# A change to a kernel

A Trainium2 kernel in Tile. Each change is traced through the code before it is run; then its result is given, and at the end why.

## The inputs

From the reference program:

~~~python
D_MODEL = 1024
BATCH = 1
SEQ = 1024
DEPTH = 1
DEC_BATCH = 8
DEC_SEQ = 1
PAST_LEN = 1024
PAGE_SIZE = 128
N_MEM = 256
NSA_HEADS = 8
NSA_KV_HEADS = 2
NSA_GROUP = NSA_HEADS // NSA_KV_HEADS
HEAD_DIM = 64
CMP_BLOCK = 32
CMP_STRIDE = 16
SEL_BLOCK = 64
SEL_TOP = 16
WINDOW = 512
Q_BLOCK = 128
N_KV_SLOTS = 4
FORCE_BONUS = 1e4
GLA_HEADS = 4
GLA_DK = 64
GLA_DV = 128
GLA_GATE_RANK = 16
GLA_GATE_TAU = 16.0
GLA_CHUNK = 64
X_HEADS = 4
X_HEAD_DIM = 128
N_BUCKETS = 32
MAX_DISTANCE = 128
D_FF = 2816
CONV_W = 3
N_BRANCH = 3
EPS = 1e-6
NEG_INF = -1e30
TINY = 1e-30
NSA_QW = NSA_HEADS * HEAD_DIM
NSA_KVW = 6 * NSA_KV_HEADS * HEAD_DIM
NSA_GW = 3 * NSA_HEADS
GLA_KW = GLA_HEADS * GLA_DK
GLA_VW = GLA_HEADS * GLA_DV
X_W = X_HEADS * X_HEAD_DIM
IN_SIZES = (NSA_QW, NSA_KVW, NSA_GW, GLA_KW, GLA_KW, GLA_VW, GLA_GATE_RANK, GLA_VW, X_W, N_BRANCH * D_MODEL)
D_IN = sum(IN_SIZES)
kernel_name = 'nsa_gla_memory_hybrid_step'
~~~

The reference program's inputs, by name, type and shape:

~~~text
x_prompt: float32 [1, 1024, 1024]
x_sample: float32 [8, 1, 1024]
cache_kv: float32 [80, 128, 4, 2, 64]
cache_win: float32 [8, 512, 2, 2, 64]
state_gla: float32 [8, 4, 64, 128]
state_conv: float32 [8, 2, 2816]
cache_mem: float32 [8, 256, 2, 4, 128]
page_table: int32 [8, 8]
mem_prompt: float32 [1, 256, 1024]
g_mix: float32 [1024]
w_in: float32 [1024, 6440]
g_nsa_q: float32 [64]
g_nsa_k: float32 [3, 64]
cmp_k_pe: float32 [32, 64]
cmp_k_w1: float32 [32, 64, 64]
cmp_k_w2: float32 [64, 64]
cmp_v_pe: float32 [32, 64]
cmp_v_w1: float32 [32, 64, 64]
cmp_v_w2: float32 [64, 64]
rel_bias: float32 [32, 8]
w_gla_gate: float32 [16, 256]
b_gla_gate: float32 [256]
g_gla_o: float32 [128]
g_mem: float32 [1024]
w_mem_kv: float32 [1024, 1024]
g_x_q: float32 [128]
g_x_k: float32 [128]
w_nsa_out: float32 [512, 1024]
w_gla_out: float32 [512, 1024]
w_x_out: float32 [512, 1024]
w_o: float32 [1024, 1024]
g_ffn: float32 [1024]
w_up: float32 [1024, 5632]
conv_w: float32 [3, 2816]
conv_b: float32 [2816]
w_down: float32 [2816, 1024]
~~~

## The kernel

This version passes the check below. Parts that the changes do not touch are left out, as marked.

~~~python
from contextlib import ExitStack
import numpy as np
import concourse.bass as bass
import concourse.tile as tile
from concourse import mybir
FT = mybir.dt.float32
FR = mybir.dt.float32r
I32 = mybir.dt.int32
AF = mybir.ActivationFunctionType
OP = mybir.AluOpType
AX = mybir.AxisListType
PSUM = bass.MemoryType.PSUM
DRAM = bass.MemoryType.DRAM
P = 128
D = 1024
S = 1024
NB = 8
NT = S + NB
# ... lines 19 to 31 stand in the diff
FT_N = FF // P
XS = 128 ** -0.5
C_Q, C_KV, C_G, C_GQ, C_GK, C_GV, C_LR, C_R, C_XQ, C_M = (
    0, 512, 1280, 1304, 1560, 1816, 2328, 2344, 2856, 3368)
SW = 1602
W_SEL, W_WIN, W_CMP = 0, 1025, 1538
def _bucket(rel):
    n = np.maximum(rel, 0)
    nf = np.maximum(n, 1).astype(np.float32)
    large = 16 + (np.log(nf / np.float32(16)) / np.float32(np.log(8.0)) * np.float32(16)).astype(np.int32)
    return np.where(n < 16, n, np.minimum(large, 31))
def _onehot(rel, ok):
    rel = np.asarray(rel).reshape(-1)
    ok = np.broadcast_to(np.asarray(ok).reshape(-1), rel.shape)
    m = np.zeros((33, rel.size), np.float32)
    m[np.where(ok, _bucket(rel), 32), np.arange(rel.size)] = 1.0
    return m
def _const_tables():
    f = {}
    p = np.arange(P)
    f["id"] = np.eye(P)
    f["mhalf"] = np.full((P, 64), -0.5)
    f["edge"] = np.where(p[None, :] > p[:, None], 0.0, NEG)
    f["glam"] = (p[:, None] <= p[None, :])
    f["gm"] = (p[:, None] // 4 == p[None, :] // 4)
    f["ohb"] = np.zeros((P, P))
# ... lines 58 to 61 left out
    f["xd"] = np.broadcast_to(np.eye(NB, 32).reshape(1, -1), (P, NB * 32))
    f["m2"] = np.stack([(p % 32) // 8 == 0, (p % 32) // 8 == 1], 1)
    f["hm"] = (p[:, None] % 8 == np.arange(8)[None, :])
    j = np.arange(17)
    f["blk"] = np.broadcast_to(j, (P, 17))
    f["forced"] = np.broadcast_to(np.where((j == 0) | (j >= 15), 1e4, 0.0), (P, 17))
    c = np.arange(P)
    ov = (c[:, None] * 16 < j[None, :] * 64 + 64) & (c[:, None] * 16 + 32 > j[None, :] * 64)
    f["ovl"] = ov & (c < 63)[:, None]
    f["s4"] = (p[:, None] % 32 == np.arange(32)[None, :])
    f["vc"] = (p >= 31)[:, None]
    f["mod8"] = (p % 8)[:, None]
    f["one"] = np.ones((P, 1))
    off, cols = {}, 0
    for k, a in f.items():
        off[k] = (cols, a.shape[1])
        cols += a.shape[1]
    big = np.concatenate([np.asarray(a, np.float32) for a in f.values()], 1)
    jj, cc = np.meshgrid(np.arange(16), np.arange(64), indexing="ij")
    sel = _onehot(1024 - (16 * cc + jj), True)
    j8, c8 = np.meshgrid(np.arange(8), np.arange(64), indexing="ij")
    wi = 8 * c8 + j8
    win = _onehot(512 - wi, wi > 0)
    cmp_ = _onehot(993 - 16 * np.arange(64), np.arange(64) < 63)
    new = _onehot(np.zeros(1, np.int64), True)
    dec = np.concatenate([sel, new, win, new, cmp_], 1)
    assert dec.shape[1] == SW
    p0, k = np.meshgrid(np.arange(16), np.arange(127), indexing="ij")
    rel = p0 + 977 - 16 * k
    cx = _onehot(rel, rel >= 0)
    rel = 255 - np.arange(383)
    near = _onehot(rel, rel >= 0)
    far = _onehot(np.full(1, 200), True)
    assert (_bucket(np.arange(113, 2000)) == 31).all()
    oh = np.concatenate([dec, cx, near, far], 1)
    return big, off, oh
_BIG, _OFF, _OH = _const_tables()
O_CX, O_NEAR, O_FAR = SW, SW + 2032, SW + 2032 + 383
# ... lines 100 to 122 stand in the diff
    wp = ctx.enter_context(pool("wp"))
    dp = ctx.enter_context(tc.tile_pool(name="dp", bufs=1, space=DRAM))
    pd = ctx.enter_context(tc.tile_pool(name="pd", bufs=2, space=PSUM))
    pt = ctx.enter_context(tc.tile_pool(name="pt", bufs=2, space=PSUM))
    ps = ctx.enter_context(tc.tile_pool(name="ps", bufs=3, space=PSUM))
    po = ctx.enter_context(tc.tile_pool(name="po", bufs=1, space=PSUM))
    def bank_d():
        return pd.tile([P, 512], FT, name="bd")
    def bank_t():
        return pt.tile([P, 512], FT, name="bt")
# ... lines 133 to 136 left out
    cb = cp.tile([P, _BIG.shape[1]], FT, name="cb")
# ... lines 138 to 142 left out
    def tr(out, in_):
        k, m = in_.shape
        if m > 64:
            PE.transpose(out, in_, ident[:k, :k])
        else:
            PE.matmul(out, in_, ident[:k, :k], start=True, stop=True)
# ... lines 149 to 155 left out
    def pcopy(out, in_):
        G.tensor_scalar(out, in_, 1.0, 0.0, op0=OP.mult, op1=OP.add)
    def rstd_of(pl, ss, n, dim):
        v = pl.tile([P, n], FT, name=f"rv{n}", bufs=2)
        r = pl.tile([P, n], FT, name=f"rr{n}", bufs=2)
        k = ss.shape[0]
        V.tensor_scalar(v[:k], ss, 1.0 / dim, EPS, op0=OP.mult, op1=OP.add)
        G.tensor_tensor(r[:k], v[:k], C("mhalf")[:k, :n], op=OP.pow)
# ... lines 164 to 166 left out
        V.tensor_tensor(lo, src, hi.bitcast(FT), op=OP.subtract)
    def weights(kt, fill):
        raw = wp.tile([P, 1024], FT, name="wraw", bufs=3)
        hi = wp.tile([P, 1024], FR, name="whi", bufs=2)
        lo = wp.tile([P, 1024], FR, name="wlo", bufs=2)
        fill(raw.rearrange("p (k m) -> p k m", m=P)[:, :kt])
# ... lines 173 to 175 left out
    def mm3(out, w, ah, al, kt):
        n, last = 0, 3 * kt - 1
        for k in range(kt):
            for a, b in ((w[0], ah), (w[0], al), (w[1], ah)):
                PE.matmul(out, a[:, k], b(k), start=n == 0, stop=n == last)
                n += 1
    def dense(kt, fill, ah, al, evac, chunks=(0, 1, 2), bank=None):
        w = weights(kt, fill)
# ... lines 184 to 189 left out
    def dense_cm(jobs, ah, al):
        ws = [weights(8, fill) for fill, _ in jobs]
        for c, (c0, c1) in enumerate(CHS):
            for w, (_, evac) in zip(ws, jobs):
# ... lines 194 to 199 left out
    def bcast(pl, name, ap, n):
        t = pl.tile([P, n], FT, name=name)
        SY.dma_start(t, bass.AP(tensor=ap.tensor, offset=ap.offset, ap=[[0, P], [1, n]]))
        return t
    def norm_block(pl, xt, k, gb, hi, lo, t0):
# ... lines 205 to 210 left out
        for h in range(2):
# ... lines 212 to 215 left out
            split(hi[:, 4 * h:4 * h + 4, t0:t0 + k], lo[:, 4 * h:4 * h + 4, t0:t0 + k], bv)
# ... lines 217 to 243 left out
    o_rows_s = A["rows_s"].rearrange("b t s k d -> (b t) (s k d)")
    o_win = A["win_p"].rearrange("b t s k d -> (b t) (s k d)")
    o_win_s = A["win_s"].rearrange("b t s k d -> b t (s k d)")
    o_mem = A["mem_kv_p"].rearrange("b (i p) s h d -> (b i) p (s h d)", p=P)
    w_in = A["w_in"].rearrange("(k p) m -> p k m", p=P)
    hctx = ExitStack()
    hp = hctx.enter_context(pool("hp"))
    h_hi = hp.tile([P, 8, NT], FR, name="h_hi")
    h_lo = hp.tile([P, 8, NT], FR, name="h_lo")
    w1 = hp.tile([P, 2, 8, 2, 64], FT, name="w1")
# ... lines 254 to 259 stand in the diff
        def silu2(o, b):
            SC.activation(o, b, AF.Tanh, scale=0.5)
            V.scalar_tensor_tensor(o, o, 1.0, b, op0=OP.add, op1=OP.mult)
        jobs = []
        row = 0
        for c0, n, fn in ((C_XQ, 4, raw_copy()), (C_GQ, 2, raw_copy(0.125)), (C_GK, 2, raw_copy()),
                          (C_GV, 4, raw_copy()), (C_R, 4, silu2)):
            for i in range(n):
                jobs.append((c0 + i * P, d_z, row, fn))
                row += 1
        for i in [br * 8 + m for br in (2, 1, 0) for m in range(8)]:
            jobs.append((C_M + i * P, d_g, i, lambda o, x: SC.activation(o, x, AF.Tanh, scale=0.5)))
        ws = weights(8, colfill(A["w_in"], jobs[0][0]))
        for n, (c0, dst, row, fn) in enumerate(jobs):
            w = ws
            for c, (t0, t1) in enumerate(CHS):
# ... lines 276 to 294 stand in the diff
    with pool("xp") as xp:
        gmix = bcast(xp, "gmix", A["g_mix"], D)
        for i in range(9):
            xt = xp.tile([P, D], FT, name="xt", bufs=3)
            k = P if i < 8 else NB
            SY.dma_start(xt[:k], xsrc[i] if i < 8 else xdec)
            norm_block(xp, xt, k, gmix, h_hi, h_lo, i * P)
    SY.dma_start(cb[:, 192:], A["big"][:, 192:])
    SY.dma_start(gqb, bass.AP(tensor=A["g_nsa_q"].tensor, offset=0, ap=[[0, P], [1, 64]]))
    V.tensor_scalar(gqb, gqb, 0.125, None, op0=OP.mult)
    SY.dma_start(gkb, bass.AP(tensor=A["g_nsa_k"].tensor, offset=0, ap=[[0, P], [64, 3], [1, 64]]))
    SY.dma_start(bfar, bass.AP(tensor=A["rel_bias"].tensor, offset=31 * 8, ap=[[0, P], [1, 8]]))
    with pool("bt") as bt_:
# ... lines 308 to 314 left out
        for c0 in range(0, n, 512):
            w = min(512, n - c0)
            b = bank_s()
            PE.matmul(b[:8, :w], rb, oh[:, c0:c0 + w], start=True, stop=True)
# ... lines 319 to 321 left out
    def cmp_weights(pl):
        pn = pl.tile([32, P], FT, name="pen")
        for s, nm in enumerate("kv"):
            src = A[f"cmp_{nm}_w1"]
            for r in range(2):
                SY.dma_start(w1[:, s, :, r], bass.AP(tensor=src.tensor, offset=r * 65536,
# ... lines 328 to 331 left out
        V.tensor_scalar(w2, w2, 0.5, None, op0=OP.mult)
# ... lines 333 to 337 left out
        for s in range(2):
            for r in range(2):
                for jp in range(8):
                    PE.matmul(b[:1, s * 64:(s + 1) * 64], pe[:, s * 16 + r * 8 + jp:s * 16 + r * 8 + jp + 1], w1[:, s, jp, r],
# ... lines 342 to 348 left out
    def mem_kv():
        with pool("xa") as xa:
            gxk = bcast(xa, "gxk", A["g_x_k"], P)
            gmem = bcast(xa, "gmem", A["g_mem"], D)
            mt_hi = xa.tile([P, 8, 256], FR, name="mt_hi")
            mt_lo = xa.tile([P, 8, 256], FR, name="mt_lo")
# ... lines 355 to 360 left out
            for half in range(2):
                mb = [bank_s(), bank_s()]
                for kk in range(4):
                    raw = wp.tile([P, 1024], FT, name="wraw", bufs=3)
                    hi = wp.tile([P, 1024], FR, name="whi", bufs=2)
                    lo = wp.tile([P, 1024], FR, name="wlo", bufs=2)
# ... lines 367 to 369 left out
                    for i in range(2):
                        for k2 in range(2):
                            k = 2 * kk + k2
                            for x, (aa, ww) in enumerate(((mt_hi, hi), (mt_lo, hi), (mt_hi, lo))):
                                PE.matmul(mb[i], aa[:, k, i * P:(i + 1) * P], ww[:, k2 * 512:(k2 + 1) * 512],
# ... lines 375 to 388 left out
    for i in range(2, 6):
        fill, evac = kvjob(i)
        dense(8, fill, hh, hl, evac)
# ... lines 392 to 394 left out
        def qfill(raw, g=g):
            for kv in range(2):
                h = kv * 4 + g
                SY.dma_start(raw[:, :, kv * 64:kv * 64 + 64], w_in[:, :, h * 64:h * 64 + 64])
        dense(8, qfill, hh, hl, lambda c, cs, b, g=g: SC.activation(qT[g][:, cs], b, AF.Copy))
    smT = ap_.tile([P, NT], FT, name="smT")
    def small(raw):
        V.memset(raw, 0.0)
        SY.dma_start(raw[:, :, 0:24], w_in[:, :, C_G:C_G + 24])
# ... lines 404 to 415 stand in the diff
            tr(dst, kvT[s][:, ts])
        sq = atx.tile([P, 256], FT, name="ksq", bufs=2)
        SC.activation(sq[:k, :128], b1[:k, 256:384], AF.Square)
        SC.activation(sq[:k, 128:], b2[:k, :128], AF.Square)
        ss = atx.tile([P, 4], FT, name="kss", bufs=2)
        V.tensor_reduce(ss[:k], sq[:k].rearrange("p (a d) -> p a d", d=64), axis=AX.X, op=OP.add)
        r = rstd_of(atx, ss[:k], 4, 64)
        row = atx.tile([P, 768], FT, name="krow", bufs=3)
        SC.activation(row[:k, :256], b1[:k, :256], AF.Copy)
# ... lines 425 to 446 left out
        for a in range(8):
            V.scalar_tensor_tensor(qn[:k, a * 64:a * 64 + 64], bq[:k, a * 64:a * 64 + 64], r[:k, a:a + 1],
                                   gqb[:k], op0=OP.mult, op1=OP.mult)
        SY.dma_start(d_q[ts] if i < 8 else d_dec[:, 768:], qn[:k])
        bg = bank_t()
        PE.matmul(bg[:k, :24], smT[:24, ts], ident[:24, :24], start=True, stop=True)
        gsrc = bg[:k, :24].rearrange("p (h x) -> p h x", x=3)
        gdst = gates[:k, i].rearrange("p (h x) -> p h x", x=3)
        SC.activation(gdst[:, :, 0:2], gsrc[:, :, 1:3], AF.Tanh, scale=0.5)
# ... lines 456 to 463 stand in the diff
        for s in range(2):
            for kv in range(2):
                xT = pl.tile([P, 8, P], FT, name="xT", bufs=2)
                for jh in range(2):
                    Xs = X(s, kv, jh)
                    b = bank_t()
                    bvw = b[:, :4 * k].rearrange("p (a c) -> p a c", c=k)
                    for a in range(4):
                        tr(bvw[:, a], Xs[:k, a * P:(a + 1) * P])
                    copy(xT[:, 4 * jh:4 * jh + 4, :k], bvw)
                for jp in range(8):
                    PE.matmul(hv[:, 2 * s + kv], w1[:, s, jp].rearrange("p r e -> p (r e)"), xT[:, jp, :k],
# ... lines 476 to 485 left out
        V.tensor_scalar(ux, ux, 0.044715, 1.0, op0=OP.mult, op1=OP.add)
        V.tensor_tensor(ux, ux, hx, op=OP.mult)
        SC.activation(ux, ux, AF.Tanh, scale=0.7978845608028654)
        V.scalar_tensor_tensor(hx, ux, 1.0, hx, op0=OP.add, op1=OP.mult)
        ob = bank_s()
        for s in range(2):
            for kv in range(2):
                o = (2 * s + kv) * 64
                PE.matmul(ob[:k, o:o + 64], hid[:, 2 * s + kv, :k], w2[:, s], start=True, stop=True)
# ... lines 495 to 500 left out
    def nsa():
# ... lines 502 to 504 left out
        kcT = n0.tile([P, 2, 64], FR, name="kcT")
        kT = n0.tile([P, 2, 2, S], FR, name="kT")
# ... lines 507 to 510 left out
        with pool("nk") as nk_:
            for i in range(8):
# ... lines 513 to 515 left out
                ks = nk_.tile([P, 4, 2, 64], FR, name="ks", bufs=2)
# ... lines 517 to 524 left out
            SY.dma_start(nb_, bass.AP(tensor=d_near.tensor, offset=d_near.offset + 127,
                                      ap=[[382, P], [P * 383, 8], [1, 256]]))
            for h in range(8):
                SY.dma_start(cbi[:, h], bass.AP(tensor=d_cx.tensor, offset=d_cx.offset + h * 8 * 2032 + 7,
# ... lines 529 to 540 left out
            kcs = nk_.tile([64, 2, 2, 64], FR, name="kcs")
# ... lines 542 to 544 left out
                tr(b[:, kv * 64:kv * 64 + 64], kcs[:, kv].rearrange("p a d -> p (a d)").bitcast(FT))
            SC.activation(kcT.rearrange("p a c -> p (a c)"), b[:, :128], AF.Copy)
        npl = nctx.enter_context(pool("np"))
        ring = npl.ring(28 * 1024 + 512, name="pring")
        prev = None
        for qb in range(8):
            for gp in range(2):
                qn = npl.tile([P, 4, 2, 64], FT, name="aq", bufs=2)
                for dup in range(2):
                    SY.dma_start(qn[:, :, dup], d_q[qb * P:(qb + 1) * P, gp * 256:(gp + 1) * 256].rearrange(
# ... lines 555 to 568 stand in the diff
    def nsa_group(npl, ring, qn, qb, gp, kT, kcT, vS, vc2, nb_, cbi, ebi):
        qt = npl.tile([P, 2, 4, P], FR, name="qt", bufs=2)
        b = bank_t()
        for i in range(4):
            tr(b[:, i * P:(i + 1) * P], qn[:, i].rearrange("p u d -> p (u d)"))
        split(qt[:, 0], qt[:, 1], b.rearrange("p (i t) -> p i t", t=P))
        mx = npl.tile([P, 4, 3], FT, name="mx", bufs=3)
        nm = npl.tile([P, 4, 3], FT, name="nm", bufs=3)
        sm = npl.tile([P, 4, 3], FT, name="sm", bufs=3)
        rs = npl.tile([P, 4, 3], FT, name="rs", bufs=3)
# ... lines 579 to 587 left out
        def scores(i, ops):
            used, bank, seen = 512, None, {}
            cnt = {br: sum(1 for x in ops if x[0] == br) for br, *_ in ops}
            for br, kap, dst, bias in ops:
                w = dst.shape[-1]
# ... lines 593 to 596 left out
                for x in range(2):
                    PE.matmul(sp, qt[:, x, i], kap, start=x == 0, stop=x == 1)
                seen[br] = seen.get(br, 0) + 1
# ... lines 600 to 613 left out
        def rescale(t, i, br):
            G.tensor_scalar(t, t, rs[:, i, br:br + 1], 1.0, op0=OP.mult, op1=OP.mult)
        def out_blocks(br, n, k0, tiles, first):
            for kb in range(n):
# ... lines 618 to 623 left out
                for kv in range(2):
                    PE.matmul(ob[kv * 64:kv * 64 + 64, :256], vS[:, br, k0 + kb, kv * 64:kv * 64 + 64], pT[:, kv],
# ... lines 626 to 628 left out
        for i in range(4):
# ... lines 630 to 632 left out
            Ss.append(t)
            ops = []
            for c0 in range(0, nf, 512):
                w = min(512, nf - c0)
                ops.append((0, kT[:, 0, kv, c0:c0 + w], t[:, c0:c0 + w], bfar[:, h:h + 1].to_broadcast([P, w])))
            ops.append((0, kT[:, 0, kv, nf:nk * P], t[:, nf:], nb_[:, h, 256 - nn * P:]))
# ... lines 639 to 644 left out
        yield
        e = 1 if qb >= 4 else 0
        wf = (nw - nn - e) * P
        for i in range(4):
# ... lines 649 to 651 left out
            Sw.append(t)
            ops = []
            if e:
                ops.append((1, kT[:, 1, kv, w0 * P:w0 * P + P], t[:, :P], ebi[:, h]))
            u0 = (7 - qb) * 8
            ops.append((2, kcT[:, kv], pc[:, kv, g2], cbi[:, h, u0:u0 + 64]))
            if wf:
                ops.append((1, kT[:, 1, kv, (w0 + e) * P:(w0 + e) * P + wf], t[:, e * P:e * P + wf],
                            bfar[:, h:h + 1].to_broadcast([P, wf])))
            ops.append((1, kT[:, 1, kv, nf:nk * P], t[:, e * P + wf:], nb_[:, h, 256 - nn * P:]))
# ... lines 662 to 672 left out
        yield
        out_blocks(0, nk, 0, Ss, True)
        yield
# ... lines 676 to 681 left out
        for g2 in range(2):
            for kv in range(2):
                PE.matmul(ob[kv * 64:kv * 64 + 64, g2 * P:(g2 + 1) * P],
# ... lines 685 to 690 left out
    def nsa_decode(dn):
# ... lines 692 to 695 left out
        for t in range(4):
            SY.dma_start(pti[:, t:t + 1], bass.AP(tensor=A["page_table"].tensor, offset=16 * t,
# ... lines 698 to 706 left out
        SY.dma_start(rb[:32], bass.AP(tensor=A["rel_bias"].tensor, offset=0, ap=[[8, 32], [0, 4], [1, 8]]))
        bias = dn.tile([R, SW], FT, name="dbias")
        for c0 in range(0, SW, 256):
# ... lines 710 to 713 left out
            PE.matmul(b[:R, :w], rb.rearrange("p a h -> p (a h)"), ohd[:, :w], start=True, stop=True)
# ... lines 715 to 733 left out
        for t in range(4):
            Gt = dn.tile([P, 16, 4, 128], FT, name="Gt")
            G.indirect_dma_start(out=Gt.rearrange("p j s f -> p (j s f)"), out_offset=None, in_=crow,
                                 in_offset=bass.IndirectOffsetOnAxis(ap=idx[:, t:t + 1], axis=0))
            Wt = dn.tile([P, 8, 2, 128], FT, name="Wt")
            SY.dma_start(Wt.rearrange("p j s f -> p (j s f)"), cwin[2 * t:2 * t + 2].rearrange("b c f -> (b c) f"))
            for b2 in range(2):
                SY.dma_start(bass.AP(tensor=o_win_s.tensor, offset=o_win_s.offset + ((2 * t + b2) * 512 + 7) * 256,
                                     ap=[[8 * 256, 63], [1, 2048]]),
                             Wt[b2 * 64 + 1:b2 * 64 + 64].rearrange("p j s f -> p (j s f)"))
                SY.dma_start(o_win_s[2 * t + b2:2 * t + b2 + 1, 0:7].rearrange("b t f -> b (t f)"),
                             Wt[b2 * 64:b2 * 64 + 1, 1:8].rearrange("p j s f -> p (j s f)"))
            def mkX(s, kv, jh, Gt=Gt):
# ... lines 747 to 755 stand in the diff
            kap = [Gt[:, j, 2] for j in range(16)] + [Wt[:, j, 0] for j in range(8)] + [kc]
            vap = [Gt[:, j, 3] for j in range(16)] + [Wt[:, j, 1] for j in range(8)] + [vc]
            pos = [j * 64 for j in range(16)] + [W_WIN + j * 64 for j in range(8)] + [W_CMP]
            for r0 in (0, 16):
                cols = [list(range(j, min(j + 4, 25))) for j in range(r0, min(r0 + 16, 25), 4)]
                KTs = []
                for js in cols:
                    b = bank_t()
                    for x, j in enumerate(js):
                        tr(b[:, x * P:(x + 1) * P], kap[j])
                    KT = dn.tile([P, 4, P], FT, name="KT", bufs=4)
                    copy(KT[:, :len(js)], b[:, :len(js) * P].rearrange("p (x c) -> p x c", c=P))
                    KTs.append(KT)
                sb = bank_s()
                for b2 in range(2):
                    for i, js in enumerate(cols):
                        n = len(js)
                        PE.matmul(sb[32 * i:32 * i + 32, :n * 64].rearrange("p (j c) -> p j c", c=64), qz[:, t, b2],
                                  KTs[i][:, :n, b2 * 64:b2 * 64 + 64], start=b2 == 0, stop=b2 == 1)
                for i, js in enumerate(cols):
                    n = len(js) * 64
                    copy(Sd[:, pos[js[0]]:pos[js[0]] + n], sb[32 * i:32 * i + 32, :n])
            sb = bank_s()
            for x in range(2):
                for b2 in range(2):
                    PE.matmul(sb[:R, x:x + 1], qz[:, t, b2], knT[:, x, 2 * t + b2:2 * t + b2 + 1],
# ... lines 782 to 788 stand in the diff
                V.tensor_scalar(nm[:, br:br + 1], mx[:, br:br + 1], -1.0, None, op0=OP.mult)
                SC.activation(Sd[:, o:o + w], Sd[:, o:o + w], AF.Exp, bias=nm[:, br:br + 1], accum_out=sm[:, br:br + 1])
            def biased(br, o, w):
                V.tensor_tensor_reduce(out=Sd[:, o:o + w], in0=Sd[:, o:o + w], in1=bias[:, o:o + w], scale=1.0,
                                       scalar=-3e38, op0=OP.add, op1=OP.max, accum_out=mx[:, br:br + 1])
            biased(2, W_CMP, 64)
            smax(2, W_CMP, 64)
            pcn = dn.tile([R, 64], FT, name="pcn")
            V.reciprocal(rr[:, 2:3], sm[:, 2:3])
            V.tensor_scalar(pcn, Sd[:, W_CMP:], rr[:, 2:3], None, op0=OP.mult)
# ... lines 799 to 803 left out
            PE.matmul(b[:R, :17], pcT, C("ovl", 64), start=True, stop=True)
            imp = dn.tile([R, 17], FT, name="imp")
            V.tensor_copy(imp, b[:R, :17])
            b = bank_t()
            PE.matmul(b[:R, :17], C("gm", R)[:, :R], imp, start=True, stop=True)
            sc = dn.tile([R, 17], FT, name="sc")
            V.tensor_tensor(sc, b[:R, :17], C("forced", R), op=OP.add)
            mn = dn.tile([R, 2], FT, name="mn_")
            V.tensor_reduce(mn[:, 0:1], sc, axis=AX.X, op=OP.min)
# ... lines 813 to 819 stand in the diff
            smax(1, W_WIN, 513)
            V.tensor_tensor(Sd[:, :1025], Sd[:, :1025], bias[:, :1025], op=OP.add)
            s3 = Sd[:, :1024].rearrange("p (j c) -> p j c", c=64)
            V.tensor_tensor(s3, s3, dm.rearrange("p a b -> p (a b)")[:, None, :].to_broadcast([R, 16, 64]), op=OP.add)
            V.tensor_reduce(mx[:, 0:1], Sd[:, :1025], axis=AX.X, op=OP.max)
            smax(0, 0, 1025)
            b = bank_t()
            PE.matmul(b[:R, :24], C("ohb", NB)[:, 32 * t:32 * t + 32], gates[:NB, 8], start=True, stop=True)
            gt = dn.tile([R, 8, 3], FT, name="gtd")
            V.tensor_tensor(gt, b[:R, :24].rearrange("p (h x) -> p h x", x=3),
                            C("hm", R)[:, :, None].to_broadcast([R, 8, 3]), op=OP.mult)
            gr = dn.tile([R, 3], FT, name="grd")
            V.tensor_reduce(gr, gt.rearrange("p h x -> p x h"), axis=AX.X, op=OP.add)
            V.reciprocal(rr, sm)
            V.tensor_tensor(gr, gr, rr, op=OP.mult)
# ... lines 835 to 841 stand in the diff
                br = 0 if j0 < 16 else (1 if j0 < 24 else 2)
                pdp = dn.tile([R, 4, 2, 64], FT, name="pdp", bufs=2)
                for b2 in range(2):
                    G.tensor_scalar(pdp[:, :n, b2], Sd[:, pos[j0]:pos[j0] + n * 64].rearrange("p (j c) -> p j c", c=64),
                                    g2[:, br, b2:b2 + 1], 1.0, op0=OP.mult, op1=OP.mult)
                b = bank_t()
                for x in range(n):
                    tr(b[:, x * R:(x + 1) * R], pdp[:, x].rearrange("p b c -> p (b c)"))
                pT = dn.tile([P, 4, R], FT, name="dpT", bufs=3)
                copy(pT[:, :n], b[:, :n * R].rearrange("p (x r) -> p x r", r=R))
                for x in range(n):
                    j = j0 + x
                    PE.matmul(ob[32 * x:32 * x + 32, :P], pT[:, x], vap[j],
# ... lines 855 to 858 left out
            for a in range(2):
                PE.matmul(vb[:R, a * P:(a + 1) * P], C("ohb", NB)[:, 32 * t:32 * t + 32],
# ... lines 861 to 868 left out
            PE.matmul(b[:, :R], od, C("s4"), start=True, stop=True)
# ... lines 870 to 873 left out
    def xatt():
        with pool("xk") as xk:
# ... lines 876 to 881 left out
            mk_hi = xk.tile([P, 4, 256], FR, name="mk_hi")
            mk_lo = xk.tile([P, 4, 256], FR, name="mk_lo")
# ... lines 884 to 892 left out
            with pool("xb") as xa:
                xq_hi = xa.tile([P, 4, S], FR, name="xq_hi")
                xq_lo = xa.tile([P, 4, S], FR, name="xq_lo")
                sb = bank_s()
                for h in range(4):
# ... lines 898 to 900 left out
                    SC.activation(xsq, xq, AF.Square)
                    V.tensor_scalar(xq_hi[:, h], xq[:, :S], gxq, None, op0=OP.mult)
                    V.scalar_tensor_tensor(xq_lo[:, h], xq[:, :S], gxq, xq_hi[:, h].bitcast(FT),
                                           op0=OP.mult, op1=OP.subtract)
                    V.tensor_scalar(xqd[:, h], xq[:, S:], gxq, None, op0=OP.mult)
                    V.tensor_copy(xsd[:, h, :NB], xsq[:, S:])
                    for i in range(8):
                        PE.matmul(sb[:, h * 8 + i:h * 8 + i + 1], xsq[:, i * P:(i + 1) * P], C("one"),
                                  start=True, stop=True)
# ... lines 910 to 916 stand in the diff
                        for x in range(2):
                            h = 2 * hf + x
                            o = b[:, x * 256:(x + 1) * 256]
                            for n, (q_, k_) in enumerate(((xq_hi, mk_hi), (xq_hi, mk_lo), (xq_lo, mk_hi))):
                                PE.matmul(o, q_[:, h, i * P:(i + 1) * P], k_[:, h], start=n == 0, stop=n == 2)
                        mx = xa.tile([P, 2], FT, name="xmx", bufs=3)
                        V.tensor_reduce(mx, b.rearrange("p (x m) -> p x m", x=2), axis=AX.X, op=OP.max, negate=True)
                        nm = xa.tile([P, 2], FT, name="xnm", bufs=3)
                        V.tensor_tensor(nm, mx, xr[:, 0:32].rearrange("p (h i) -> p i h", h=4)[:, i, 2 * hf:2 * hf + 2],
# ... lines 926 to 934 left out
                        for x in range(2):
                            G.tensor_scalar(pr[:, x], pr[:, x], rc[:, x:x + 1], 1.0, op0=OP.mult, op1=OP.mult)
# ... lines 937 to 942 left out
                        pts.append(pT)
                    ob = bank_o()
                    for h in range(4):
                        for m in range(2):
                            PE.matmul(ob[:, h * P:(h + 1) * P], mkv[:, m, 512 + h * P:512 + (h + 1) * P],
                                      pts[h // 2][:, h % 2, m], start=m == 0, stop=m == 1)
                    ot = xa.tile([P, 512], FT, name="xot", bufs=2)
                    copy(ot, ob)
                    SY.dma_start(d_o[2].rearrange("(h p) t -> p h t", p=P)[:, :, i * P:(i + 1) * P],
                                 ot.rearrange("p (h t) -> p h t", t=P))
            with pool("xd") as xd:
                xm = C("xd").rearrange("p (b c) -> p b c", c=32)[:, None].to_broadcast([P, 4, NB, 32])
                qz = xd.tile([P, 4, NB, 32], FT, name="xqz")
                V.tensor_tensor(qz, xm, xqd[:, :, :, None].to_broadcast([P, 4, NB, 32]), op=OP.mult)
                vv = xd.tile([P, NB, 2, 512], FT, name="xvv")
# ... lines 958 to 964 stand in the diff
                    kTt = xd.tile([P, 4, 2, P], FT, name="xkT", bufs=2)
                    for m in range(2):
                        tb = bank_t()
                        for h in range(4):
                            tr(tb[:, h * P:(h + 1) * P], kk[:, m, h * P:(h + 1) * P])
                        copy(kTt[:, :, m], tb.rearrange("p (h t) -> p h t", t=P))
                    for h in range(4):
                        PE.matmul(sb[32 * h:32 * h + 32, :256], qz[:, h, b], kTt[:, h].rearrange("p m t -> p (m t)"),
                                  start=b == 0, stop=b == NB - 1)
# ... lines 974 to 988 left out
                for b in range(NB):
                    for m in range(2):
                        for h in range(4):
                            PE.matmul(ob[32 * h:32 * h + 32, :P], pz[:, m, h, b], vv[:, b, m, h * P:(h + 1) * P],
                                      start=b == 0 and m == 0, stop=b == NB - 1 and m == 1)
                on = xd.tile([P, P], FT, name="dxo")
                copy(on, ob[:, :P])
                tb = bank_t()
                tr(tb[:, :P], on)
                V.tensor_copy(odec[:, 2], tb[:, :P].rearrange("p (h c) -> p h c", c=32)[:, :, :NB])
    def gla():
        with pool("gp") as gpl:
# ... lines 1001 to 1014 left out
            for a in range(2):
                for c0, c1 in CHS:
                    b = bank_s()
                    PE.matmul(b[:, :c1 - c0], wg[:, a * P:(a + 1) * P], lrT[:, c0:c1], start=True, stop=True)
# ... lines 1019 to 1049 left out
            Sst = gpl.tile([P, 2, P], FT, name="Sst")
            elast = gpl.tile([P, 2, 8], FT, name="elast")
            for a in range(2):
                for c in range(8):
                    V.tensor_tensor_scan(la[:, a, c * P:(c + 1) * P], ones, la[:, a, c * P:(c + 1) * P], 0.0,
                                         op0=OP.mult, op1=OP.add)
                SC.activation(elast[:, a], la[:, a, :S].rearrange("p (c t) -> p c t", t=P)[:, :, P - 1], AF.Exp)
            qz_ = []
            for i in range(4):
                t = gpl.tile([P, 2, 320], FT, name=f"qz{i}_")
# ... lines 1060 to 1066 stand in the diff
                for a in range(2):
                    cc = la[:, a, c * P:(c + 1) * P]
                    qq = qg[:, a, c * P:(c + 1) * P]
                    kk = kg[:, a, c * P:(c + 1) * P]
                    dm = gpl.tile([P, P], FT, name="dm", bufs=2)
                    c2 = cc.rearrange("p (x t) -> p x t", t=64)
                    V.tensor_tensor(dm.rearrange("p (x t) -> p x t", t=64), c2,
                                    c2[:, :, 31:32].to_broadcast([P, 2, 64]), op=OP.subtract)
                    e1 = gpl.tile([P, 5, P], FT, name="e1", bufs=2)
                    SC.activation(e1[:, 0], dm, AF.Exp)
# ... lines 1077 to 1084 left out
                    G.tensor_tensor(w[:, 0], kk, e1[:, 1], op=OP.mult)
# ... lines 1086 to 1091 left out
                    G.tensor_tensor(w[:, 1], kk, e1[:, 3], op=OP.mult)
                    V.tensor_tensor(w[:, 2, :64], kk[:, :64], e1[:, 4, :64], op=OP.mult)
                    for h2 in range(2):
                        o = (2 * a + h2) * P
                        PE.matmul(ab[:, o:o + 64], w[:, 0], qz[:, h2, :64], start=True, stop=True)
                        PE.matmul(ab[0:64, o + 64:o + P], w[:, 2, :64], qz[:, h2, 256:320], start=True, stop=True)
                        PE.matmul(ab[64:P, o + 64:o + P], w[:, 0, 64:], qz[:, h2, 64:128], start=True, stop=True)
# ... lines 1099 to 1101 left out
                    for h2 in range(2):
                        PE.matmul(ub[h2 * 64:h2 * 64 + 64, a * P:(a + 1) * P], kt_[:, a, h2 * 64:h2 * 64 + 64],
# ... lines 1104 to 1108 left out
                for h in range(4):
                    a, h2 = divmod(h, 2)
                    PE.matmul(ob[:, h * P:(h + 1) * P], att[:, h], vn[:, c, h * P:(h + 1) * P], start=True, stop=c == 0)
                    if c:
                        PE.matmul(ob[:, h * P:(h + 1) * P], qz_[2 * (c % 2) + a][:, h2, 128:256], Sst[:, a],
# ... lines 1114 to 1121 left out
                on = gpl.tile([P, 512], FT, name="gon", bufs=1)
                V.tensor_tensor(on.rearrange("p (h e) -> p h e", e=P), ob.rearrange("p (h e) -> p h e", e=P),
                                r[:, :, None].to_broadcast([P, 4, P]), op=OP.mult)
                tb = bank_t()
                for h in range(4):
                    tr(tb[:, h * P:(h + 1) * P], on[:, h * P:(h + 1) * P])
# ... lines 1128 to 1133 left out
        with pool("gdl") as gdl:
# ... lines 1135 to 1153 left out
            for b in range(NB):
                vb = gdl.tile([P, 2, P], FT, name="vb", bufs=2)
                for h2 in range(2):
                    SY.dma_start(vb[h2 * 64:h2 * 64 + 64],
                                 bass.AP(tensor=d_v.tensor, offset=d_v.offset + b * 512 + h2 * P,
                                         ap=[[0, 64], [256, 2], [1, P]]))
                for a in range(2):
# ... lines 1161 to 1164 left out
                    PE.matmul(ob[r0:r0 + 32, :P], qz[:, a, b], sd[:, b, a], start=b < 4 and a == 0,
                              stop=b >= 4 and a == 1)
            for a in range(2):
                SY.dma_start(A["gla_s"].rearrange("b (a x) d e -> a (x d) b e", a=2)[a], sd[:, :, a])
            r = rstd_heads(gdl, "d", ob[:, :P], P, 1, P)
            on = gdl.tile([P, P], FT, name="don")
            V.tensor_scalar(on, ob[:, :P], r[:, 0:1], None, op0=OP.mult)
            tb = bank_t()
            tr(tb[:, :P], on)
            for h in range(4):
# ... lines 1175 to 1191 stand in the diff
    m_lo = fq.tile([P, 8, NT], FR, name="m_lo")
    with pool("mo", side="right") as mo:
        acc = mo.tile([P, 8, NT], FT, name="acc")
        for n, (br, wname) in enumerate(((2, "w_x_out"), (1, "w_gla_out"), (0, "w_nsa_out"))):
            o_hi, o_lo = [], []
            for h in range(4):
                of = mo.tile([P, NT], FT, name="of", bufs=2)
                SY.dma_start(of[:, :S], d_o[br][h * P:(h + 1) * P])
                V.tensor_copy(of[:, S:], odec[:, br, h])
                o_hi.append(mo.tile([P, NT], FR, name="o_hi", bufs=5))
                o_lo.append(mo.tile([P, NT], FR, name="o_lo", bufs=5))
                split(o_hi[h], o_lo[h], of)
            for m in range(8):
# ... lines 1205 to 1213 left out
                def mevac(c, cs, b, m=m, n=n, tg=tg):
# ... lines 1215 to 1217 left out
                    tmp = mo.tile([P, CW], FT, name="mtmp", bufs=2)[:, :b.shape[-1]]
                    V.scalar_tensor_tensor(tmp, tg[:, cs], 1.0, b, op0=OP.add, op1=OP.mult)
                    G.tensor_tensor(acc[:, m, cs], acc[:, m, cs], tmp, op=OP.add)
# ... lines 1221 to 1226 left out
    with pool("wo", side="right") as wo:
        w_o = A["w_o"].rearrange("(k p) m -> k p m", p=P)
        oh_, ol_ = [], []
        for k in range(8):
            raw = wp.tile([P, 1024], FT, name="wraw", bufs=3)
            SY.dma_start(raw, w_o[k])
            oh_.append(wo.tile([P, D], FR, name=f"oh{k}"))
            ol_.append(wo.tile([P, D], FR, name=f"ol{k}"))
            split(oh_[k], ol_[k], raw)
        gffn = bcast(wo, "gffn", A["g_ffn"], D)
        for i in (8, 0, 1, 2, 3, 4, 5, 6, 7):
# ... lines 1238 to 1241 left out
            for hf in range(2):
# ... lines 1243 to 1245 left out
                for j in range(8):
                    for a_, w_ in ((m_hi, oh_), (m_lo, oh_), (m_hi, ol_)):
                        PE.matmul(b[:k], a_[:, j, ts], w_[j][:, cs], start=n == 0, stop=n == 23)
# ... lines 1249 to 1279 left out
    for gi, grp in enumerate(groups):
        ats = []
        for f in grp:
# ... lines 1283 to 1286 left out
            def gevac(c, cs, b, gx_=gx_, dv=dv):
                n = b.shape[-1] - (NB if c == 2 else 0)
# ... lines 1289 to 1296 left out
            G.tensor_scalar(cv[:, :n], gx_[:, :n], cwt[:, 0, f:f + 1], cwt[:, 3, f:f + 1], op0=OP.mult, op1=OP.add)
# ... lines 1298 to 1300 left out
            a_hi = fp.tile([P, NT], FR, name="a_hi", bufs=5)
            a_lo = fp.tile([P, NT], FR, name="a_lo", bufs=5)
            cvd = cv[:, 2 + S:2 + S + 24].rearrange("p (b x) -> p b x", x=3)[:, :, 0]
            def uevac(c, cs, b, cv=cv, cvd=cvd, a_hi=a_hi, a_lo=a_lo):
                w = b.shape[-1]
                n = w - (NB if c == 2 else 0)
                t = fp.tile([P, CW], FT, name="au", bufs=2)
# ... lines 1308 to 1312 left out
            ats.append((a_hi, a_lo))
        last = gi == len(groups) - 1
# ... lines 1315 to 1320 left out
        if not last:
# ... lines 1322 to 1327 left out
        for k in range(2):
            raw = wp.tile([P, 1024], FT, name="wraw", bufs=3)
            hi = wp.tile([P, 1024], FR, name="whi", bufs=2)
            lo = wp.tile([P, 1024], FR, name="wlo", bufs=2)
            SY.dma_start(raw, wd[:, k])
            split(hi, lo, raw)
            wl.append((hi, lo))
# ... lines 1335 to 1343 left out
        xl = fq.tile([P, 8, NT], FR, name="m_hi").bitcast(FT)
        xe = fq.tile([P, 8, NT], FR, name="m_lo").bitcast(FT)
# ... lines 1346 to 1348 left out
        for c, (c0, c1) in enumerate(CHS):
            cs = slice(c0, c1)
            for m in range(8):
# ... lines 1352 to 1354 left out
                for k in range(2):
                    for w_, a_ in ((0, 0), (0, 1), (1, 0)):
                        PE.matmul(b, wl[k][w_][:, ms], ats[k][a_][:, cs], start=n == 0, stop=n == 5)
                        n += 1
                devac(m, c, cs, b)
            for i in ((0, 1, 2), (3, 4, 5), (6, 7, 8))[c]:
                k = P if i < 8 else NB
                xt = xl[:, i, :D] if i < 8 else xe[:, 0, :D]
                for hf in range(2):
                    b = bank_t()
                    for a in range(4):
                        tr(b[:k, a * P:(a + 1) * P], yacc[:, 4 * hf + a, i * P:i * P + k])
                    V.tensor_tensor(xt[:k, hf * 512:(hf + 1) * 512], xt[:k, hf * 512:(hf + 1) * 512], b[:k], op=OP.add)
                if i < 8:
                    SY.dma_start(A["y_p"].rearrange("b (i p) d -> (b i) p d", p=P)[i], xt)
                else:
                    SY.dma_start(A["y_s"].rearrange("b t d -> (b t) d"), xt[:k])
_INS = ["x_prompt", "x_sample", "cache_kv", "cache_win", "state_gla", "state_conv", "cache_mem", "page_table",
        "mem_prompt", "g_mix", "w_in", "g_nsa_q", "g_nsa_k", "cmp_k_pe", "cmp_k_w1", "cmp_k_w2", "cmp_v_pe",
        "cmp_v_w1", "cmp_v_w2", "rel_bias", "w_gla_gate", "b_gla_gate", "g_gla_o", "g_mem", "w_mem_kv", "g_x_q",
        "g_x_k", "w_nsa_out", "w_gla_out", "w_x_out", "w_o", "g_ffn", "w_up", "conv_w", "conv_b", "w_down"]
_OUTS = [("y_p", (1, 1024, 1024)), ("y_s", (8, 1, 1024)), ("rows_p", (1, 1024, 4, 2, 64)),
         ("win_p", (1, 512, 2, 2, 64)), ("gla_p", (1, 4, 64, 128)), ("conv_p", (1, 2, 2816)),
         ("mem_kv_p", (1, 256, 2, 4, 128)), ("rows_s", (8, 1, 4, 2, 64)), ("win_s", (8, 512, 2, 2, 64)),
         ("gla_s", (8, 4, 64, 128)), ("conv_s", (8, 2, 2816))]
def build(inputs):
    import concourse.bacc as bacc
    nc = bacc.Bacc("TRN2", target_bir_lowering=False, num_devices=1)
    arrays = {n: np.ascontiguousarray(inputs[n]) for n in _INS}
    arrays["big"], arrays["oh"] = _BIG, _OH
    A = {}
    for n, a in arrays.items():
        A[n] = nc.dram_tensor(f"in_{n}", a.shape, mybir.dt.from_np(a.dtype), kind="ExternalInput").ap()
    for n, shape in _OUTS:
        A[n] = nc.dram_tensor(f"out_{n}", shape, FT, kind="ExternalOutput").ap()
# ... lines 1390 to 1393 left out
def kernel(**inputs):
# ... lines 1395 to 1397 left out
    return tuple(r.results[0][f"out_{n}"] for n, _ in _OUTS)
~~~

## The check

Each version is built for the chip and then run in the instruction-level simulator with its race detector on. The run must end, and the outputs must be finite and agree with the reference within bounds. A version can fail by a data race, a semaphore race, a deadlock, NaN or inf, wrong values, a read of memory that it has not written, or a refusal by the build. The simulator fills memory that was never written with NaN and refuses most reads of bytes that still belong to an earlier tile. Tile gives a tile its slot at its first write; tiles of one tag take their slots in the order in which the code first writes them, while other ready work may be reordered; a deadlock over slots is found when the kernel is built.

## Change 1, to the kernel above

~~~diff
--- before.py
+++ after.py
@@ -19,13 +19,8 @@
 CHS = ((0, 384), (384, 768), (768, NT))
 CW = 384
 LOW = 30000
-T_NAT = 0
-T_NSA = (0, 0, 0, 0)
-T_DEC = (0, 0, 0, 0, 0)
-T_X = 0
-T_XD = 0
-T_GLA = 0
-R_NSA = R_DEC = R_X = R_GLA = 0.0
+UNIT = 4
+SLOW = mybir.DependencyInfo(mybir.DependencyClass.Sync, mybir.DependencyReason.SCHED_ONLY)
 EPS = 1e-6
 NEG = -1e30
 FF = 2816
@@ -100,23 +95,7 @@
 N_OH = _OH.shape[1]
 def body(ctx, tc, A):
     nc = tc.nc
-    V, SC, G, TE, SY = nc.vector, nc.scalar, nc.gpsimd, nc.tensor, nc.sync
-    pace = dict(rate=0.0, owed=0.0)
-    class PE:
-        @staticmethod
-        def matmul(out, lhsT, rhs, start, stop):
-            TE.matmul(out, lhsT, rhs, start=start, stop=stop)
-            n = int(np.prod(rhs.shape[1:]))
-            owe(n if rhs.dtype == FR else 4 * n)
-        @staticmethod
-        def transpose(out, in_, idn):
-            TE.transpose(out, in_, idn)
-            owe(2 * idn.shape[1])
-    def owe(cols):
-        pace["owed"] += pace["rate"] * cols
-        while pace["owed"] > 8 * CW:
-            pace["owed"] -= 8 * CW
-            tick()
+    V, SC, G, PE, SY = nc.vector, nc.scalar, nc.gpsimd, nc.tensor, nc.sync
     def pool(name, side=None):
         return tc.tile_pool(name=name, bufs=1, side=side, reuse_waits="tile")
     cp = ctx.enter_context(pool("cp"))
@@ -254,6 +233,7 @@
     w2 = hp.tile([64, 2, 64], FT, name="w2")
     hh = lambda k: h_hi[:, k]
     hl = lambda k: h_lo[:, k]
+    unit = dict(n=0, last=None)
     def fill_steps():
         def raw_copy(scale=1.0):
             return lambda o, b: SC.activation(o, b, AF.Copy, scale=scale)
@@ -276,19 +256,16 @@
                 b = bank_d()[:, :t1 - t0]
                 for k in range(8):
                     for x, (wi, act) in enumerate(((0, h_hi), (0, h_lo), (1, h_hi))):
-                        TE.matmul(b, w[wi][:, k], act[:, k, t0:t1], start=k == 0 and x == 0, stop=k == 7 and x == 2)
-                    if k in (2, 5):
-                        yield
+                        m = PE.matmul(b, w[wi][:, k], act[:, k, t0:t1], start=k == 0 and x == 0, stop=k == 7 and x == 2)
+                        if unit["n"] % UNIT == 0 and unit["last"] is not None:
+                            tc.add_manual_dep(m.ins, unit["last"].ins.name, SLOW, reason="fill")
+                        unit["n"] += 1
+                        unit["last"] = m
                 if c == 0 and n + 1 < len(jobs):
                     ws = weights(8, colfill(A["w_in"], jobs[n + 1][0]))
                 st = hp.tile([P, CW], FT, name="st", bufs=4)[:, :t1 - t0]
                 fn(st, b)
                 SY.dma_start(dst[row * P:(row + 1) * P, t0:t1], st)
-                yield
-    fg = fill_steps()
-    def tick(n=1):
-        for _ in range(n):
-            next(fg, None)
     actx = ExitStack()
     ap_ = actx.enter_context(pool("ap"))
     kvT = [ap_.tile([P, NT], FT, name=f"kvT{i}") for i in range(6)]
@@ -404,12 +381,13 @@
         SY.dma_start(raw[:, :, 32:48], w_in[:, :, C_LR:C_LR + 16])
     dense(8, small, hh, hl, lambda c, cs, b: SC.activation(smT[:, cs], b, AF.Copy))
     SY.dma_start(d_lr, smT[32:48])
+    with tc.high_priority(offset=-LOW):
+        fill_steps()
     atx = actx.enter_context(pool("at"))
     cmp_weights(atx)
     for i in range(9):
         k = P if i < 8 else NB
         ts = slice(i * P, i * P + k)
-        tick(T_NAT)
         b1, b2 = bank_t(), bank_t()
         for s in range(6):
             dst = b1[:k, s * P:(s + 1) * P] if s < 4 else b2[:k, (s - 4) * P:(s - 3) * P]
@@ -456,8 +434,6 @@
         SC.activation(gdst[:, :, 2], gsrc[:, :, 0], AF.Tanh, scale=0.5)
         V.tensor_scalar(gates[:k, i], gates[:k, i], 1.0, 0.5, op0=OP.add, op1=OP.mult)
     actx.close()
-    with tc.high_priority(offset=-LOW):
-        tick(1000)
     def compress(pl, X, k):
         hb = bank_s()
         hv = hb[:, :4 * k].rearrange("p (a c) -> p a c", c=k)
@@ -555,14 +531,10 @@
                         "p (a d) -> p a d", d=64))
                 g = nsa_group(npl, ring, qn, qb, gp, kT, kcT, vS, vc2, nb_, cbi, ebi)
                 next(g)
-                tick(T_NSA[0])
                 if prev:
                     next(prev, None)
-                tick(T_NSA[1])
                 next(g)
-                tick(T_NSA[2])
                 next(g)
-                tick(T_NSA[3])
                 prev = g
         next(prev, None)
         nctx.close()
@@ -747,9 +719,7 @@
                 X = dn.tile([P, 512], FT, name="Xd", bufs=2)
                 pcopy(X.rearrange("p (j d) -> p j d", d=64), Gt[:, 8 * jh:8 * jh + 8, s, kv * 64:kv * 64 + 64])
                 return X
-            tick(T_DEC[0])
             kc, vps = compress(dn, mkX, P)
-            tick(T_DEC[1])
             vc = dn.tile([P, 128], FT, name="vcd", bufs=2)
             SC.activation(vc, vps, AF.Copy)
             Sd = dn.tile([R, SW], FT, name="Sd")
@@ -782,7 +752,6 @@
                               start=b2 == 0, stop=b2 == 1)
             V.tensor_copy(Sd[:, 1024:1025], sb[:R, 0:1])
             V.tensor_copy(Sd[:, 1537:1538], sb[:R, 1:2])
-            tick(T_DEC[2])
             st = dn.tile([R, 4, 3], FT, name="dst_", bufs=2)
             mx, nm, sm, rr = (st[:, i] for i in range(4))
             def smax(br, o, w):
@@ -813,7 +782,6 @@
             V.scalar_tensor_tensor(imp, sc, mn[:, 0:1], C("blk", R), op0=OP.is_equal, op1=OP.mult)
             V.tensor_reduce(mn[:, 1:2], imp, axis=AX.X, op=OP.max)
             V.tensor_scalar(sc, C("blk", R), mn[:, 1:2], NEG, op0=OP.is_equal, op1=OP.mult)
-            tick(T_DEC[3])
             dm = dn.tile([R, 16, 4], FT, name="dmm")
             V.tensor_copy(dm, sc[:, :16, None].to_broadcast([R, 16, 4]))
             biased(1, W_WIN, 513)
@@ -835,7 +803,6 @@
             g2 = dn.tile([R, 3, 2], FT, name="g2d")
             V.tensor_tensor(g2, gr[:, :, None].to_broadcast([R, 3, 2]), C("m2", R)[:, None, :].to_broadcast([R, 3, 2]),
                             op=OP.mult)
-            tick(T_DEC[4])
             ob = bank_o()
             for j0 in range(0, 25, 4):
                 n = min(4, 25 - j0)
@@ -910,7 +877,6 @@
                     PE.matmul(sb[32 * h:32 * h + 32, 32:33], xsd[:, h], C("one"), start=True, stop=True)
                 xr = rstd_of(xk, sb[:, :33], 33, P)
                 for i in range(8):
-                    tick(T_X)
                     pts = []
                     for hf in range(2):
                         b = bank_s()
@@ -958,7 +924,6 @@
                 sb = bank_o()
                 cm = A["cache_mem"].rearrange("b (m p) s h d -> b p m s (h d)", p=P)
                 for b in range(NB):
-                    tick(T_XD)
                     kk = xd.tile([P, 2, 512], FT, name="xkk", bufs=2)
                     SY.dma_start(kk, cm[b, :, :, 0])
                     SY.dma_start(vv[:, b], cm[b, :, :, 1])
@@ -1060,7 +1025,6 @@
                 V.memset(t, 0.0)
                 qz_.append(t)
             for c in range(8):
-                tick(T_GLA)
                 ab = bank_s()
                 ub = bank_o()
                 kt_ = gpl.tile([P, 2, P], FT, name="kt_", bufs=2)
@@ -1175,17 +1139,11 @@
                 src = tb[:, :P].rearrange("p (m x h) -> p x m h", m=4, h=4)[:, 0:2, :, h]
                 V.scalar_tensor_tensor(odec[:, 1, h].rearrange("p (x m) -> p x m", x=2), src, go,
                                        rd[:, h].rearrange("p (x m) -> p x m", x=2), op0=OP.mult, op1=OP.mult)
-    pace["rate"] = R_NSA
     nsa()
-    pace["rate"] = R_DEC
     with pool("dn") as dn:
         nsa_decode(dn)
-    pace["rate"] = R_X
     xatt()
-    pace["rate"] = R_GLA
     gla()
-    pace["rate"] = 0.0
-    tick(1000)
     hctx.close()
     fq = ctx.enter_context(pool("fq"))
     m_hi = fq.tile([P, 8, NT], FR, name="m_hi")
~~~

### Trace

1. The hunks in order.
- Constants: the `T_*` and `R_*` names go; `UNIT = 4` and `SLOW` (class `Sync`, reason `SCHED_ONLY`) come in.
- The `PE` wrapper, `pace` and `owe` go; `PE` is now `nc.tensor`.
- `unit = dict(n=0, last=None)` is added.
- `fill_steps` loses its `yield`s; every fourth matmul gets `tc.add_manual_dep`; `fg` and `tick` go. Touches `bd` (pool `pd`, 2 slots), `st` (4 slots), `wraw` (3), `whi`/`wlo` (2 each), `d_z`, `d_g`.
- `fill_steps()` is called at low priority before pool `at` opens; `tick(T_NAT)` goes.
- `tick(1000)` after `actx.close()` goes.
- The zero ticks in `nsa`, `nsa_decode`, `xatt`, `gla` go.
- The `pace["rate"]` lines and the final `tick(1000)` go.

2. What did the removed code emit? All `T_*` are 0, so those ticks ran no step. All rates are 0.0, so `owed` stayed 0 and `owe` never ticked. Jobs: 4+2+2+4+4 = 16 plus 24 = 40. Each job has 3 chunks with 3 yields, so 360 yields in all, under 1000. The first `tick(1000)` therefore emitted the whole fill, and the last one emitted nothing. No instruction and no wait leaves with the removed lines. Calls to `PE.matmul(out, lhsT, rhs, start=, stop=)` and `PE.transpose(out, in_, ident)` match what the wrapper passed to `TE`. No printed line still uses `tick`, `TE` or `pace`.

3. The move: who writes what the fill reads? `h_hi` and `h_lo` are written by `norm_block` in pool `xp`, well before the new call. `w_in` is an input. The fill writes `d_z` rows 0 to 15 and `d_g` rows 0 to 23. The readers are left out; the call moved earlier in program order, so any reader that followed the old site also follows the new one. The printed natural-layout loop reads `kvT`, `smT` and PSUM banks from `bank_t()`, none of which the fill writes.

4. Does the move create a slot cycle? New first-write order for `whi`/`wlo`: the earlier `dense` and `dense_cm` calls and `mem_kv`, `small`, then jobs 0 to 39, then later users. Job 0 loads before the loop. Job n+1 loads after chunk 0 of job n and takes the slot of job n−1, whose last readers are the chunk-2 matmuls of job n−1, earlier in program order. At job 38 the load of job 39 is the last; at n = 39 the test `n + 1 < len(jobs)` is false. `bd` is taken 120 times over 2 slots; tile j needs `fn(st, b)` of tile j−2. `st` tile j needs the store of tile j−4. Every wait points backward. The printed loop in pool `at` uses `bank_t`, and `cmp_weights` prints no `wp` tile, so swapping them with the fill reorders no shared tag. Parts of both are left out.

5. Space. `st` is 4 × 384 × 4 = 6144 bytes a partition in `hp`. It was first requested after `actx.close()` and is now requested while `ap` is open. The pool total cannot be formed from the printed lines. `hp` was already open across `ap` and `at`, and low priority does not change the size of `st`. No overflow follows from what is printed.

6. The manual edge, run by hand. Each chunk has 8 × 3 = 24 matmuls, and 24 is a multiple of 4, so the pattern repeats in each chunk. The total is 40 × 72 = 2880 matmuls.
- n = 0: `last` is None, no edge.
- n = 4 (k = 1, x = 1): edge with matmul 3 (k = 1, x = 0), same bank.
- n = 24: the `start=True` matmul of chunk 1, edge with matmul 23, the `stop=True` matmul of chunk 0, other bank.
- n = 1440 (job 20, chunk 0, first matmul): edge with matmul 1439.
- n = 2876: last edge, with matmul 2875.
That makes 719 edges, each between neighbours on TensorE.

7. Which way does the edge point? The call is `tc.add_manual_dep(m.ins, unit["last"].ins.name, SLOW, reason="fill")`. The parameter names `from_inst, to_inst.name` admit two readings. In one, `m` must run before `last`; at n = 4 both accumulate into the same `b` with `last` written first, so that would be a cycle. In the other, the edge runs from the dependent instruction to the one it depends on. Tile's sibling `issue_after(ins)` adds an edge "to `ins`" from each instruction that must queue behind `ins`. In that usage `from` is the later instruction and `to` is the earlier one. Here `from` is `m`, the later, and `to` is `last`, the earlier. The edge agrees with program order and with the accumulation order, so no cycle arises from it.

8. Can the `Sync` edge hang or race? It puts matmul 4u behind matmul 4u−1 on the same engine. The Trainium skill's page "TensorE: Matmul & The Clock Gate" states that matmuls start and end in program order, so the earlier matmul is ahead in the queue and completes without help from the later one. The kernel adds no semaphore of its own. The edge only adds ordering, so no access loses a wait.

9. Can the gaps between units corrupt an open accumulation? The scheduler may place other matmuls between units while `b` is mid-group. The Trainium skill's page "PSUM — Partial Sum Buffer" states that a first-in-group matmul clears written-bits only in the bank holding its output. `b` is a `[P, 512]` fp32 tile, one whole bank of `pd`. Other work uses `pt` (2), `ps` (3) and `po` (1), and 2+2+3+1 = 8 banks, all disjoint. Later `bd` users come after the fill in first-write order and get a slot only on release. The flags `start=k == 0 and x == 0` and `stop=k == 7 and x == 2` are unchanged, so each group sums the same 24 products.

10. Legality of the new names. `SLOW` uses `DependencyClass.Sync` and `DependencyReason.SCHED_ONLY`; the Trainium skill does not say which members and pairings exist. `m.ins` relies on the handle that `nc.tensor.matmul` returns. No engine operand is new. No printed line shows a refusal.

11. Weighing. The emitted instructions equal those of the passing version, moved ahead of the `at` loop, plus 719 ordering edges. No fault is certain. Possible ones, in order of meeting: a builder refusal of the `Sync`/`SCHED_ONLY` pairing or of the 6144 bytes, then a build-time cycle if the edge direction were the reverse of step 7. The riskiest new item is the `add_manual_dep` line, closed by its argument order, later instruction first and `unit["last"].ins.name` second. The riskiest access, the interrupted accumulation in `b`, is closed by `pd.tile([P, 512], FT, name="bd")` owning its bank. The version is expected to pass.

Verdict before the run: it passes the check (chance of passing: 70 in 100).

### Result

The version passed the check.

## Why change 1 passed

A near version produced NaN or inf:

~~~text
NonfiniteError: d_z_90 has 132096 nan elements, 100%
~~~

From that version to this one (the hunks that bear on the fault; 3 others are left out):

~~~diff
--- before.py
+++ after.py
@@ -19,5 +19,7 @@
 CHS = ((0, 384), (384, 768), (768, NT))
 CW = 384
-FILL = {}
+LOW = 30000
+UNIT = 4
+SLOW = mybir.DependencyInfo(mybir.DependencyClass.Sync, mybir.DependencyReason.SCHED_ONLY)
 EPS = 1e-6
 NEG = -1e30
@@ -94,27 +96,5 @@
 def body(ctx, tc, A):
     nc = tc.nc
-    V, SC, G, TE, SY = nc.vector, nc.scalar, nc.gpsimd, nc.tensor, nc.sync
-    pace = dict(on=False, at=0)
-    def pinned(ins):
-        if pace["on"]:
-            tc.keep_in_program_order(ins)
-        return ins
-    def filled():
-        if pace["on"]:
-            tick(FILL.get(pace["at"], 0))
-            pace["at"] += 1
-    class PE:
-        @staticmethod
-        def matmul(out, lhsT, rhs, start, stop):
-            filled()
-            i = pinned(TE.matmul(out, lhsT, rhs, start=start, stop=stop))
-            if pace["on"]:
-                _LOG.append(i.ins.name)
-        @staticmethod
-        def transpose(out, in_, idn):
-            filled()
-            i = pinned(TE.transpose(out, in_, idn))
-            if pace["on"]:
-                _LOG.append(i.ins.name)
+    V, SC, G, PE, SY = nc.vector, nc.scalar, nc.gpsimd, nc.tensor, nc.sync
     def pool(name, side=None):
         return tc.tile_pool(name=name, bufs=1, side=side, reuse_waits="tile")
@@ -285,9 +267,4 @@
                 fn(st, b)
                 SY.dma_start(dst[row * P:(row + 1) * P, t0:t1], st)
-                yield
-    fg = fill_steps()
-    def tick(n):
-        for _ in range(n):
-            next(fg, None)
     actx = ExitStack()
     ap_ = actx.enter_context(pool("ap"))
@@ -405,5 +382,6 @@
     dense(8, small, hh, hl, lambda c, cs, b: SC.activation(smT[:, cs], b, AF.Copy))
     SY.dma_start(d_lr, smT[32:48])
-    pace["on"] = True
+    with tc.high_priority(offset=-LOW):
+        fill_steps()
     atx = actx.enter_context(pool("at"))
     cmp_weights(atx)
@@ -1167,6 +1145,4 @@
     xatt()
     gla()
-    tick(100000)
-    pace["on"] = False
     hctx.close()
     fq = ctx.enter_context(pool("fq"))
~~~

The exposed place is where the fill's stores `SY.dma_start(dst[row * P:(row + 1) * P, t0:t1], st)` stand in program order. Tile makes a read wait only for writes traced before it. This rule rests on the code and the message, not on a skill page. The line that keeps it right is `fill_steps()` under `tc.high_priority(offset=-LOW)`, ahead of `nsa()`, `xatt()` and `gla()`. With the `yield`s gone, the call traces all 40 jobs there, so each later read of `d_z` waits for its store however late the low-priority work runs.

In the near version the fill was a generator advanced by `tick(FILL.get(pace["at"], 0))`. With `FILL = {}`, which no printed line fills, every such tick was 0 steps, so the whole fill came from `tick(100000)` after `gla()`. The first read of `d_z` met unwritten DRAM, which the simulator fills with NaN. The count fits: 132096 = 128 × 1032, one block of `P` rows by `NT` columns, all NaN. The reader is left out; it is likely the load of `xq` in `xatt`, since the first four blocks come from `C_XQ`. Before change 1, the `tick(1000)` after `actx.close()` gave the same protection, covering all 360 yields.

The 719 `add_manual_dep` edges add ordering between neighbouring matmuls and change no operand or flag. Behaviour on a chip: not run.

The trace in hindsight. Step 3 decided it: "any reader that followed the old site also follows the new one", supported by step 2's count of 360 yields under 1000. The readers of `d_z` were left out, so it rested on program order alone. Step 11 ranked the manual edge as riskiest and did not return to this placement, which is what the near version broke. Step 4 rested partly on left-out lines of `cmp_weights` and the `at` loop, step 5 on a total that could not be formed, step 7 on a direction inferred from `issue_after`. The pass settles these for the build: `Sync` with `SCHED_ONLY` is accepted, the 6144 bytes of `st` fit, and the edges close no cycle.

To carry over. When a change moves or re-paces a producer that stores to a DRAM scratch tensor, count the steps actually emitted at each call site and confirm that every store is traced before the first read of that tensor. Lowering the producer's priority is safe only once that program order holds.
